# A change to a kernel

A Trainium2 kernel in Tile. Each change is traced through the code before it is run; then its result is given, and at the end why.

## The inputs

From the reference program:

~~~python
D_MODEL = 1024
BATCH = 1
SEQ = 2048
DEPTH = 1
GRID_W = 64
F32 = jnp.float32
EPS = 1e-6
HY_WIDTH = D_MODEL // 4
NA_HEAD_DIM = 64
NA_WIDTH = D_MODEL // 2
NA_HEADS = NA_WIDTH // NA_HEAD_DIM
POOL_WIDTH = D_MODEL // 4
POOL_WINDOWS = (2, 4, 8, 16)
POOL_GROUPS = len(POOL_WINDOWS)
POOL_GROUP_DIM = POOL_WIDTH // POOL_GROUPS
IN_WIDTH = 3 * HY_WIDTH + 3 * NA_WIDTH + POOL_WIDTH
SHORT_CONV = 3
FILTER_EMB = 33
FILTER_BANDS = (FILTER_EMB - 1) // 2
FILTER_HIDDEN = 64
DECAY_FAST = 0.3
DECAY_SLOW = 1.5
DECAY_TARGET = 1e-2
NA_KH_MAX = 8
NA_KW = 16
N_EXPERTS = 16
EC_CAPACITY = 2
EXPERT_FF = 2 * D_MODEL
kernel_name = 'hybrid_hyena_natten_pool_ecmoe_encoder'
_drawn_inputs = setup_inputs
def setup_inputs(seed: int = 0) -> dict:
    key = jax.random.key(seed)
    ks = jax.random.split(key, 24)
    n = lambda k, s, sc: jax.random.normal(k, s, F32) * sc
    gain = lambda k, s: 1.0 + 0.02 * jax.random.normal(k, s, F32)
    L_ = DEPTH
    return {
        'x': jax.random.normal(ks[0], (BATCH, SEQ, D_MODEL), F32),
        'norm1_g': gain(ks[1], (L_, D_MODEL)),
        'w_in': n(ks[2], (L_, D_MODEL, IN_WIDTH), D_MODEL ** -0.5),
        'hy_short_w': n(ks[3], (L_, SHORT_CONV, 3 * HY_WIDTH), SHORT_CONV ** -0.5),
        'hy_short_b': n(ks[4], (L_, 3 * HY_WIDTH), 0.02),
        'hy_f_w1': n(ks[5], (L_, FILTER_EMB, FILTER_HIDDEN), FILTER_EMB ** -0.5),
        'hy_f_b1': n(ks[6], (L_, FILTER_HIDDEN), 0.02),
        'hy_f_w2': n(ks[7], (L_, FILTER_HIDDEN, FILTER_HIDDEN), FILTER_HIDDEN ** -0.5),
        'hy_f_b2': n(ks[8], (L_, FILTER_HIDDEN), 0.02),
        'hy_f_wout': n(ks[9], (L_, FILTER_HIDDEN, 2 * HY_WIDTH), FILTER_HIDDEN ** -0.5),
        'hy_f_freq': gain(ks[10], (L_, FILTER_HIDDEN)),
        'hy_skip': n(ks[11], (L_, HY_WIDTH), 1.0),
        'na_rpb': n(ks[12], (L_, NA_HEADS, 2 * NA_KH_MAX - 1, 2 * NA_KW - 1), 0.02),
        'pool_w': n(ks[13], (L_, POOL_GROUPS, POOL_GROUP_DIM, POOL_GROUP_DIM), POOL_GROUP_DIM ** -0.5),
        'pool_scale': 1.0 + 0.1 * jax.random.normal(ks[14], (L_, POOL_WIDTH), F32),
        'mix_norm_g': gain(ks[15], (L_, D_MODEL)),
        'w_out': n(ks[16], (L_, D_MODEL, D_MODEL), D_MODEL ** -0.5),
        'norm2_g': gain(ks[17], (L_, D_MODEL)),
        'w_router': n(ks[18], (L_, D_MODEL, N_EXPERTS), D_MODEL ** -0.5),
        'w_gate': n(ks[19], (L_, N_EXPERTS, D_MODEL, EXPERT_FF), D_MODEL ** -0.5),
        'w_up': n(ks[20], (L_, N_EXPERTS, D_MODEL, EXPERT_FF), D_MODEL ** -0.5),
        'w_down': n(ks[21], (L_, N_EXPERTS, EXPERT_FF, D_MODEL), EXPERT_FF ** -0.5),
        'final_g': gain(ks[22], (D_MODEL,)),
    }
def setup_inputs(seed=0):
    import zlib
    import numpy as np
    out = dict(_drawn_inputs(seed))
    spreads = {}
    factors = {'hy_short_b': 3.504,
     'hy_f_b1': 3.81,
     'hy_f_b2': 3.735,
     'hy_f_freq': 4.953,
     'na_rpb': 4.748,
     'mix_norm_g': 3.292,
     'norm2_g': 4.972,
     'final_g': 2.827}
    for name, (base, spread) in spreads.items():
        noise = np.random.default_rng([zlib.crc32(name.encode()), seed]).standard_normal(out[name].shape)
        drawn = base * np.exp(spread * noise) if base else spread * noise
        out[name] = __import__('jax').numpy.asarray(drawn.astype(out[name].dtype))
    for name, factor in factors.items():
        out[name] = (out[name] * factor).astype(out[name].dtype)
    return out
~~~

## The kernel

This version passes the check below. Parts that the changes do not touch are left out, as marked.

~~~python
import contextlib
import itertools
import math
import numpy as np
import concourse.bass as bass
import concourse.tile as tile
from concourse import mybir
F = mybir.dt.float32
R = mybir.dt.float32r
BF = mybir.dt.bfloat16
I32 = mybir.dt.int32
U32 = mybir.dt.uint32
AF = mybir.ActivationFunctionType
OP = mybir.AluOpType
AX = mybir.AxisListType
PSUM = bass.MemoryType.PSUM
DRAM = bass.MemoryType.DRAM
L = 2048
D = 1024
EPS = 1e-6
NE = 16
CAP = 256
FF = 2048
BIG = 1.0e30
MAGIC = 12582912.0
TWO_PI_BELOW = 6.283185
def _consts():
# ... lines 28 to 42 left out
        inv[:, 1, :, a, :] = -np.sin(tt) * (2.0 / 4096.0)
    alt = 1.0 - 2.0 * (n1 % 2)
    fwd[:, :, 0, 0, 1] = alt[:, None]
    inv[0, 1, :, 0, :] = alt[None, :] * (2.0 / 4096.0)
    c["dft_f"] = np.ascontiguousarray(fwd.reshape(128, 16, 2, 128)).astype(np.float32)
    c["dft_i"] = np.ascontiguousarray(inv.reshape(128, 16, 2, 128)).astype(np.float32)
    k2 = np.arange(16)
    ph = 2.0 * np.pi * ((n2[:, None] * k2[None, :]) % 16) / 16.0
    cs, sn = np.cos(ph), np.sin(ph)
    ph32 = 2.0 * np.pi * ((n2[:, None] * (1 + 2 * k2[None, :])) % 32) / 32.0
    c32, s32 = np.cos(ph32), np.sin(ph32)
    z = np.zeros((4, 2, 16, 2, 4, 16))
    zw = np.zeros_like(z)
    iv = np.zeros((2, 4, 16, 4, 2, 16))
    for s in range(4):
        z[s, 0, :, 0, s, :] = cs
        z[s, 1, :, 0, s, :] = sn
        z[s, 0, :, 1, s, :] = -sn
        z[s, 1, :, 1, s, :] = cs
        zw[s, :, :, 0, s, :] = -z[s, :, :, 1, s, :]
        zw[s, :, :, 1, s, :] = z[s, :, :, 0, s, :]
        iv[0, s, :, s, 0, :] = cs.T
        iv[1, s, :, s, 0, :] = -sn.T
        iv[0, s, :, s, 1, :] = sn.T
        iv[1, s, :, s, 1, :] = cs.T
    z0, zw0, iv0 = z.copy(), zw.copy(), iv.copy()
    z0[0] = 0.0
    zw0[0] = 0.0
    iv0[:, 0] = 0.0
    alt2 = 1.0 - 2.0 * (n2 % 2)
    z0[0, 0, :, 0, 0, 0] = 1.0
    z0[0, 0, :, 1, 0, 0] = alt2
    iv0[0, 0, 0, 0, 0, :] = 0.5
    iv0[1, 0, 0, 0, 0, :] = 0.5 * alt2
    for q in range(1, 8):
        z0[0, 0, :, 0, 0, q] = cs[:, q]
        z0[0, 0, :, 1, 0, q] = -sn[:, q]
        zw0[0, 0, :, 0, 0, q] = sn[:, q]
        zw0[0, 0, :, 1, 0, q] = cs[:, q]
        iv0[0, 0, q, 0, 0, :] = cs[:, q]
        iv0[1, 0, q, 0, 0, :] = -sn[:, q]
    for q in range(8):
        z0[0, 1, :, 0, 0, 8 + q] = c32[:, q]
        z0[0, 1, :, 1, 0, 8 + q] = -s32[:, q]
        zw0[0, 1, :, 0, 0, 8 + q] = s32[:, q]
        zw0[0, 1, :, 1, 0, 8 + q] = c32[:, q]
        iv0[0, 0, 8 + q, 0, 1, :] = c32[:, q]
        iv0[1, 0, 8 + q, 0, 1, :] = -s32[:, q]
    mats = [m.reshape(128, 128) for m in (z, zw, iv, z0, zw0, iv0)]
    c["dft_2"] = np.ascontiguousarray(np.stack(mats, axis=1)).astype(np.float32)
    f32 = np.float32
    t = np.linspace(0.0, 1.0, L, dtype=f32)[:, None]
    ang = (f32(2.0 * math.pi) * np.arange(L, dtype=f32)[:, None] / f32(L)).astype(f32)
    fb = np.linspace(1e-4, 15, 16, dtype=f32)[None, :]
    arg = (fb * ang).astype(f32)
    z = np.concatenate([t, np.cos(arg), -np.sin(arg)], axis=-1).astype(f32)
    rev = np.zeros(L, dtype=np.int64)
    rev[1:] = L - np.arange(1, L)
    c["feat"] = np.ascontiguousarray(np.stack([z.T, z[rev].T], axis=1))
    deltas = np.abs(np.linspace(math.log(1e-2) / 0.3, math.log(1e-2) / 1.5, 256, dtype=f32))
    dec = np.exp((-t * deltas).astype(f32)).astype(f32)
    decr = dec[rev].copy()
    decr[0] = 0.0
    dd = np.stack([dec.reshape(128, 16, 256), decr.reshape(128, 16, 256)], axis=2)
    c["decay"] = np.ascontiguousarray(dd)
    wr = np.zeros((128, 2), f32)
    edge = np.zeros((128, 2, 16), f32)
    for g, w in enumerate((2, 4, 8, 16)):
        rows = slice((g % 2) * 64, (g % 2) * 64 + 64)
        wr[rows, g // 2] = 1.0 / w
        for q in range(16):
            tt = q if q < 8 else L - 16 + q
            cnt = min(L, tt + w // 2) - max(0, tt - w // 2)
            edge[rows, g // 2, q] = f32(1.0) / f32(cnt)
    c["pool_e"] = np.concatenate([wr, edge.reshape(128, 32)], axis=1)
    p = np.arange(128)
    c["same_e"] = (p[:, None] % 16 == p[None, :] % 16).astype(f32)
    c["prev_e"] = ((p[:, None] % 16 == p[None, :] % 16) & (p[:, None] // 16 < p[None, :] // 16)).astype(f32)
    c["iota"] = np.tile(np.arange(256, dtype=f32)[None], (128, 1))
# ... lines 122 to 126 left out
def _layouts(a):
    f = np.zeros((128, 451), np.float32)
    f[0:33, 0:64] = a["hy_f_w1"][0]
    for h in range(2):
        r = slice(h * 64, h * 64 + 64)
        f[r, 64 + h * 64:128 + h * 64] = a["hy_f_w2"][0]
        f[r, 192:448] = a["hy_f_wout"][0][:, h * 256:h * 256 + 256]
        for q, n in enumerate(("hy_f_b1", "hy_f_b2", "hy_f_freq")):
            f[r, 448 + q] = a[n][0]
    g = np.zeros((128, 258), np.float32)
    for k in range(4):
        r = (k % 2) * 64
        g[r:r + 64, (k // 2) * 128 + r:(k // 2) * 128 + r + 64] = a["pool_w"][0][k]
    g[:, 256:258] = a["pool_scale"][0].reshape(2, 128).T
    h = np.zeros((128, 26), np.float32)
    h[:, 0:18] = a["hy_short_w"][0].reshape(3, 6, 128).transpose(2, 1, 0).reshape(128, 18)
    h[:, 18:24] = a["hy_short_b"][0].reshape(6, 128).T
    h[:, 24:26] = a["hy_skip"][0].reshape(2, 128).T
    rpb = a["na_rpb"][0][:, ::-1, ::-1].reshape(2, 4, 15, 31).transpose(0, 2, 1, 3)
    return {"par_f": f, "par_p": g, "par_h": h, "rpb_r": np.ascontiguousarray(rpb).reshape(120, 31)}
def _bc(ap, n, rows=128):
    return bass.AP(tensor=ap.tensor, offset=ap.offset, ap=[[0, rows], [1, n]])
class Trunk:
    def __init__(self, tc, i, o, c):
        self.tc, self.nc, self.i, self.o, self.c = tc, tc.nc, i, o, c
        self.n = 0
    def name(self, s):
        self.n += 1
        return f"{s}_{self.n}"
    def sb(self, pool, shape, tag, dt=F, bufs=None):
        kw = {} if bufs is None else {"bufs": bufs}
        return pool.tile(list(shape), dt, tag=tag, name=self.name(tag), **kw)
    def bank(self, tag, shape=(128, 512)):
        pool, bufs = self.psb[tag]
        return pool.tile(list(shape), F, tag=tag, name=self.name(tag), bufs=bufs)
    def rms(self, pool, ss, n, w):
        a = self.sb(pool, [128, w], f"rms_a{w}", bufs=2)
        self.nc.gpsimd.tensor_scalar(a, ss, 1.0 / n, EPS, op0=OP.mult, op1=OP.add)
        r = self.sb(pool, [128, w], f"rms_r{w}", bufs=2)
        self.nc.gpsimd.tensor_tensor(r, a, self.mhalf[:, 0:w], op=OP.pow)
        self.mark = self.nc.cur_bb.bb.instructions[-1]
        return r
    def split(self, hi, lo, src):
        self.nc.scalar.activation(hi, src, AF.Copy)
        self.nc.vector.tensor_tensor(lo, src, hi.bitcast(F), op=OP.subtract)
    def mm3(self, out, lh, ll, rh, rl, start, stop):
        mm = self.nc.tensor.matmul
        mm(out, lhsT=lh, rhs=rh, start=start, stop=False)
        mm(out, lhsT=lh, rhs=rl, start=False, stop=False)
        mm(out, lhsT=ll, rhs=rh, start=False, stop=stop)
    def proj(self, pool, half):
        nc, i = self.nc, self.i
        x = i["x"].rearrange("b s d -> (b s) d")
        w_in = i["w_in"][0].rearrange("(c p) n -> p c n", p=128)
        if half == 0:
            self.g1 = self.sb(pool, [128, D], "g1", bufs=1)
        hh, hl = [], []
        for ch in range(2):
            chunk = half * 2 + ch
            th = self.sb(pool, [128, 8, 512], "hT_h", R, bufs=2)
            tl = self.sb(pool, [128, 8, 512], "hT_l", R, bufs=2)
            for t in range(4):
                xt = self.sb(pool, [128, D], "x1", bufs=3)
                nc.sync.dma_start(xt, x[(chunk * 4 + t) * 128:(chunk * 4 + t + 1) * 128])
                if chunk + t == 0:
                    nc.sync.dma_start(self.g1, _bc(i["norm1_g"], D))
                sq = self.sb(pool, [128, D], "sq1", BF, bufs=1)
                ss = self.sb(pool, [128, 1], "ss1", bufs=3)
                nc.scalar.activation(sq, xt, AF.Square, accum_out=ss)
                rs = self.rms(pool, ss, D, 1)
                nc.vector.scalar_tensor_tensor(xt, xt, rs, self.g1, op0=OP.mult, op1=OP.mult)
                for q in range(2):
                    pt = self.bank("tp")
                    for d in range(4):
                        dd = q * 4 + d
                        nc.tensor.transpose(pt[:, d * 128:(d + 1) * 128], xt[:, dd * 128:(dd + 1) * 128], self.ident)
                    pv = pt.rearrange("p (d t) -> p d t", d=4)
                    self.split(th[:, q * 4:q * 4 + 4, t * 128:(t + 1) * 128],
                               tl[:, q * 4:q * 4 + 4, t * 128:(t + 1) * 128], pv)
            hh.append(th)
            hl.append(tl)
        for s in (9, 0, 1, 2, 5, 6, 7, 8, 3, 4):
            if s == 3:
                rows = slice(half * 16, half * 16 + 16)
                for k, (c0, k0, nk) in enumerate(self.CB):
                    nc.gpsimd.dma_start(self.Vc[k][rows], self.Vd.rearrange("(r c) n -> r c n", c=64)[rows, k0:k0 + nk])
            wh, wl = [], []
            for q in range(2):
                raw = self.sb(pool, [128, 4, 256], "w1_r", bufs=2)
                nc.sync.dma_start(raw, w_in[:, q * 4:q * 4 + 4, s * 256:(s + 1) * 256])
                h = self.sb(pool, [128, 4, 256], "w1_h", R, bufs=4)
                l = self.sb(pool, [128, 4, 256], "w1_l", R, bufs=4)
                self.split(h, l, raw)
                wh += [h[:, d] for d in range(4)]
                wl += [l[:, d] for d in range(4)]
            for ch in range(2):
                chunk = half * 2 + ch
                for m in range(2):
                    pt = self.bank("mm")
                    if s in (7, 8):
                        for t2 in range(2):
                            sl = slice((m * 2 + t2) * 128, (m * 2 + t2 + 1) * 128)
                            for d in range(8):
                                self.mm3(pt[:, t2 * 256:(t2 + 1) * 256], hh[ch][:, d, sl], hl[ch][:, d, sl],
                                         wh[d], wl[d], d == 0, d == 7)
                        ev = self.sb(pool, [128, 2, 256], "e2", bufs=6)
                        nc.scalar.activation(ev, pt.rearrange("p (a b) -> p a b", a=2), AF.Copy)
                        t0 = (chunk * 4 + m * 2) * 128
                        dst = self.Vd[t0:t0 + 256, (s - 7) * 256:(s - 6) * 256]
                        nc.scalar.dma_start(dst.rearrange("(a p) n -> p a n", p=128), ev)
                        yield s
                        continue
                    for d in range(8):
                        self.mm3(pt, wh[d][:, m * 128:(m + 1) * 128], wl[d][:, m * 128:(m + 1) * 128],
                                 hh[ch][:, d, :], hl[ch][:, d, :], d == 0, d == 7)
                    tok = slice(chunk * 512, chunk * 512 + 512)
                    if s in (3, 4):
# ... lines 244 to 251 left out
                        for eng, dst, src in ((nc.scalar, self.QHd, qh), (nc.gpsimd, self.QLd, ql)):
                            eng.dma_start(dst[r0:r0 + 128, tok].bitcast(F), src.rearrange("p b r c -> p (b r c)").bitcast(F))
                    elif s in (5, 6):
                        kh = self.sb(pool, [128, 512], "e2", R, bufs=6)
                        kl = self.sb(pool, [128, 512], "e2", R, bufs=6)
                        self.split(kh, kl, pt)
                        r0 = (s - 5) * 256 + m * 128
                        nc.scalar.dma_start(self.KHd[r0:r0 + 128, tok].bitcast(F), kh.bitcast(F))
                        nc.gpsimd.dma_start(self.KLd[r0:r0 + 128, tok].bitcast(F), kl.bitcast(F))
                    else:
                        ev = self.sb(pool, [128, 512], "e2", bufs=6)
                        nc.scalar.activation(ev, pt, AF.Copy)
                        r0 = (s if s < 3 else 3) * 256 + m * 128
                        nc.scalar.dma_start(self.Ud[r0:r0 + 128, tok], ev)
                    yield s
    def filt(self, pool):
        nc, i, c = self.nc, self.i, self.c
        sb = lambda shape, tag, dt=F, bufs=1: self.sb(pool, shape, tag, dt, bufs)
        t2 = lambda shape=(128, 512): sb(shape, "t2", F, 8)
        t4 = lambda shape: sb(shape, "t4", F, 5)
        pf = sb([128, 451], "f_par")
        nc.gpsimd.dma_start(pf, c["par_f"])
        nc.gpsimd.dma_start(self.d2, c["dft_2"])
        w1, w2, wo = pf[0:33, 0:64], pf[:, 64:192], pf[:, 192:448]
        par = sb([128, 4], "fpar")
        nc.vector.tensor_copy(par[:, 0:3], pf[:, 448:451])
        nc.vector.tensor_scalar(par[:, 3:4], par[:, 2:3], 1.0 / (2.0 * math.pi), None, op0=OP.mult)
        def sine(out, src, b):
            u, k, r = t2(), t2(), t2()
            nc.vector.tensor_scalar(u, src, par[:, b:b + 1], par[:, 3:4], op0=OP.add, op1=OP.mult)
            nc.vector.tensor_scalar(k, u, MAGIC, None, op0=OP.add)
            nc.vector.scalar_tensor_tensor(r, k, MAGIC, u, op0=OP.subtract, op1=OP.subtract, reverse1=True)
            nc.scalar.activation(out, r, AF.Sin, scale=TWO_PI_BELOW)
# ... lines 285 to 321 left out
        for g4 in range(8):
# ... lines 323 to 334 left out
    def to_groups(self, ev, dst, a, n0, pa):
        self.nc.scalar.activation(ev, pa, AF.Copy)
        v = dst.rearrange("(a g) (r n) c -> a (g r) n c", a=2, n=16)
        self.nc.scalar.dma_start(v[a, :, n0:n0 + 2, :], ev)
    def hyena(self, pool):
        nc, i, c = self.nc, self.i, self.c
        sb = lambda shape, tag, dt=F, bufs=1: self.sb(pool, shape, tag, dt, bufs)
        t2 = lambda: sb([128, 2, 256], "t2", F, 4)
        t4 = lambda shape: sb(shape, "t4", F, 5)
        ph = sb([128, 26], "hy_par")
        nc.gpsimd.dma_start(ph, c["par_h"])
        sw = ph[:, 0:18].rearrange("p (t k) -> p t k", k=3)
        sbias, skip = ph[:, 18:24], ph[:, 24:26]
        N = 1024
        def conv(t, y, part):
            u = t4([128, N + 2])
            a = part * N
            lo, hi = max(a - 1, 0), min(a + N + 1, L)
            if part == 0:
                nc.gpsimd.memset(u[:, 0:1], 0.0)
            else:
                nc.gpsimd.memset(u[:, N + 1:N + 2], 0.0)
            nc.gpsimd.dma_start(u[:, lo - a + 1:hi - a + 1], self.Ud[t * 128:(t + 1) * 128, lo:hi])
            nc.scalar.activation(y, u[:, 1:N + 1], AF.Identity, scale=sw[:, t, 1:2], bias=sbias[:, t:t + 1])
            nc.vector.scalar_tensor_tensor(y, u[:, 0:N], sw[:, t, 0:1], y, op0=OP.mult, op1=OP.add)
            nc.vector.scalar_tensor_tensor(y, u[:, 2:N + 2], sw[:, t, 2:3], y, op0=OP.mult, op1=OP.add)
        zs = [sb([128, L], f"hy_z{h}") for h in range(2)]
        zt = [sb([128, 8, 256], "hy_zt", F, 2) for q in range(2)]
        for h in range(2):
            z = zs[h]
            for part in range(2):
                zp = z[:, part * N:part * N + N]
                x1 = t4([128, N])
                conv(2 + h, x1, part)
                conv(4 + h, zp, part)
# ... lines 370 to 372 left out
            for q in range(4):
                pt = self.bank("fl", (128, 4, 128))
                for e in range(4):
                    nc.tensor.transpose(pt[:, e, :], zv[:, q * 4 + e, :], self.ident)
                nc.scalar.activation(zt[q // 2][:, (q % 2) * 4:(q % 2) * 4 + 4, h * 128:h * 128 + 128], pt, AF.Copy)
            yield
        for q in range(8):
# ... lines 380 to 382 left out
            for a in range(2):
                pa = self.bank("fl", (128, 2, 256))
                for e in range(2):
                    nn = n0 + e
                    nc.tensor.matmul(pa[:, e, :], lhsT=fm[:, e, a, :], rhs=zt[nn // 8][:, nn % 8, :], start=True, stop=True)
                self.to_groups(t2(), self.Zd, a, n0, pa)
            yield
        for g4 in range(8):
            gr = slice(g4 * 4, g4 * 4 + 4)
            at = t4([128, 4, 256])
            nc.gpsimd.dma_start(at, self.Zd[gr].rearrange("g p n -> p g n"))
            h1 = t4([128, 4, 256])
            h2 = t4([128, 4, 256])
            src = self.Hd[gr].rearrange("g p n -> p g n")
            nc.gpsimd.dma_start(h1[0:64], src[0:64])
            if g4:
                nc.gpsimd.dma_start(h1[64:128], src[0:64])
            else:
                nc.gpsimd.dma_start(h1[64:128, 1:4], src[0:64, 1:4])
                nc.gpsimd.dma_start(h1[65:128, 0], src[1:64, 0])
                nc.gpsimd.dma_start(h1[64:65, 0], src[64:65, 0])
            for q in range(2):
                nc.gpsimd.dma_start(h2[q * 64:q * 64 + 64], src[64:128])
            for g2 in range(2):
                gs = slice(g2 * 2, g2 * 2 + 2)
                pz = self.bank("fl", (128, 2, 256))
                for e in range(2):
                    k = 3 if g4 * 4 + g2 * 2 + e == 0 else 0
                    nc.tensor.matmul(pz[:, e, :], lhsT=self.d2[:, k, :], rhs=at[:, g2 * 2 + e, :], start=True, stop=True)
                y1 = t2()
                nc.vector.tensor_tensor(y1, pz, h1[:, gs], op=OP.mult)
                pw = self.bank("fl", (128, 2, 256))
                for e in range(2):
                    k = 3 if g4 * 4 + g2 * 2 + e == 0 else 0
                    nc.tensor.matmul(pw[:, e, :], lhsT=self.d2[:, k + 1, :], rhs=at[:, g2 * 2 + e, :], start=True, stop=True)
                y2 = t2()
                nc.vector.tensor_tensor(y2, pw, h2[:, gs], op=OP.mult)
                nc.vector.tensor_tensor(y1, y1, y2, op=OP.add)
                pb = self.bank("fl", (128, 2, 256))
                for e in range(2):
                    k = 5 if g4 * 4 + g2 * 2 + e == 0 else 2
                    nc.tensor.matmul(pb[:, e, :], lhsT=self.d2[:, k, :], rhs=y1[:, e, :], start=True, stop=True)
                bt = t2()
                nc.scalar.activation(bt, pb, AF.Copy)
                g0 = g4 * 4 + g2 * 2
                nc.scalar.dma_start(self.Bd[g0:g0 + 2].rearrange("g p n -> p g n"), bt)
                yield
        x0 = []
        for h in range(2):
            x = sb([128, L], "hy_zt", F, 2)
            for part in range(2):
                conv(h, x[:, part * N:part * N + N], part)
            x0.append(x)
            yield
        bv = self.Bd.rearrange("(a g) (r n) c -> (g r) a n c", a=2, n=16)
        for q in range(8):
            gi = sb([128, 2, 2, 128], "f_dft", F, 2)
            nc.gpsimd.dma_start(gi, c["dft_i"][:, q * 2:q * 2 + 2])
            bt = t4([128, 2, 2, 256])
            nc.gpsimd.dma_start(bt, bv[:, :, q * 2:q * 2 + 2, :])
            py = self.bank("fl", (128, 2, 2, 128))
            for h in range(2):
                for e in range(2):
                    for a in range(2):
                        nc.tensor.matmul(py[:, h, e, :], lhsT=bt[:, a, e, h * 128:h * 128 + 128], rhs=gi[:, e, a, :],
                                         start=a == 0, stop=a == 1)
            for h in range(2):
                zv = zs[h].rearrange("p (a b) -> p b a", b=16)[:, q * 2:q * 2 + 2, :]
                nc.vector.scalar_tensor_tensor(zv, zv, skip[:, h:h + 1], py[:, h], op0=OP.mult, op1=OP.add)
            yield
        for h in range(2):
            nc.gpsimd.tensor_tensor(x0[h], x0[h], zs[h], op=OP.mult)
            nc.gpsimd.dma_start(self.Yhd[h * 128:(h + 1) * 128, :], x0[h])
            yield
    def pooling(self, pool):
        nc, i, c = self.nc, self.i, self.c
        sb = lambda shape, tag, dt=F, bufs=1: self.sb(pool, shape, tag, dt, bufs)
        pp_ = sb([128, 258], "po_par")
        nc.gpsimd.dma_start(pp_, c["par_p"])
        pw = pp_[:, 0:256].rearrange("p (h n) -> p h n", h=2)
        scale = pp_[:, 256:258]
        pe = sb([128, 34], "po_e")
        nc.gpsimd.dma_start(pe, c["pool_e"])
        wr = pe[:, 0:2]
        we = pe[:, 2:34].rearrange("p (h n) -> p h n", h=2)
        N = 512
        W = N + 16
        add = lambda o, a, b: nc.vector.tensor_tensor(o, a, b, op=OP.add)
        for q in range(4):
            for h in range(2):
                u = sb([128, W], "po_u", F, 2)
                lo, hi = max(q * N - 8, 0), min(q * N + N + 8, L)
                if q == 0:
                    nc.gpsimd.memset(u[:, 0:8], 0.0)
                if q == 3:
                    nc.gpsimd.memset(u[:, W - 8:W], 0.0)
                nc.gpsimd.dma_start(u[:, lo - q * N + 8:hi - q * N + 8], self.Ud[768 + h * 128:768 + (h + 1) * 128, lo:hi])
                a = sb([128, W], "po_a", F, 2)
                b = sb([128, W], "po_b", F, 2)
                add(a[:, 1:W], u[:, 0:W - 1], u[:, 1:W])
                if h == 0:
                    nc.gpsimd.tensor_copy(b[0:64, 8:N + 8], a[0:64, 8:N + 8])
                    add(b[64:128, 8:N + 8], a[64:128, 7:N + 7], a[64:128, 9:N + 9])
                else:
                    add(b[:, 2:W - 1], a[:, 1:W - 2], a[:, 3:W])
                    add(a[:, 4:W - 3], b[:, 2:W - 5], b[:, 6:W - 1])
                    nc.gpsimd.tensor_copy(b[0:64, 8:N + 8], a[0:64, 8:N + 8])
                    add(b[64:128, 8:N + 8], a[64:128, 4:N + 4], a[64:128, 12:N + 12])
                d = sb([128, N], "po_d", F, 2)
                nc.vector.scalar_tensor_tensor(d, b[:, 8:N + 8], wr[:, h:h + 1], u[:, 8:N + 8], op0=OP.mult, op1=OP.subtract)
                if q in (0, 3):
                    p = 0 if q == 0 else N - 8
                    e = sb([128, 8], "po_t", F, 2)
                    nc.vector.tensor_tensor(e, b[:, 8 + p:16 + p], we[:, h, (8 if p else 0):(16 if p else 8)], op=OP.mult)
                    nc.vector.tensor_tensor(d[:, p:p + 8], e, u[:, 8 + p:16 + p], op=OP.subtract)
                pp = self.bank("fl")
                nc.tensor.matmul(pp, lhsT=pw[:, h, :], rhs=d, start=True, stop=True)
                y = sb([128, N], "po_y", F, 2)
                nc.scalar.activation(y, pp, AF.Copy, scale=scale[:, h:h + 1])
                nc.scalar.dma_start(self.Ypd[h * 128:(h + 1) * 128, q * N:(q + 1) * N], y)
                yield
    CB = ((0, 0, 24), (16, 8, 32), (32, 24, 32), (48, 40, 24))
    RB = ((0, 0, 11), (8, 4, 15), (16, 12, 15), (24, 20, 12))
    def bias_tables(self, pool):
        nc = self.nc
        big = self.sb(pool, [128, 704], "t4", bufs=5)
        nc.gpsimd.memset(big, BIG)
        neg = self.sb(pool, [120, 31], "b_n")
        nc.sync.dma_start(neg, self.c["rpb_r"])
        nc.gpsimd.tensor_scalar(neg, neg, -1.0, None, op0=OP.mult)
        nc.sync.dma_start(self.Nd, neg)
        cols = (((0, 9, 8, 0, 0, 1), (9, 7, 7, -1, 8, 0)), ((0, 16, 16, -1, 8, 0),), ((0, 9, 8, -1, 8, 0), (9, 7, 0, 0, 9, 1)))
        for k, cb in enumerate((0, 1, 3)):
            nk = self.CB[cb][2]
            nc.sync.dma_start(self.Cd[k].rearrange("q (x r) c -> (q x) (r c)", x=8), big[:, 0:15 * nk])
            yield
            for h in range(2):
                dst = self.Ce[k].rearrange("v q (x r) -> (v q x) r", x=4)[h * 512:h * 512 + 512]
                nc.sync.dma_start(dst.rearrange("(p x) r -> p x r", x=4),
                                  big[:, None, 0:22 * nk].to_broadcast([128, 4, 22 * nk]))
                yield
        for k, cb in enumerate((0, 1, 3)):
            nk = self.CB[cb][2]
            dst, src = self.Cd[k], self.Nd
            for q0, n, w, ws, d, ds in cols[k]:
                nc.sync.dma_start(
                    bass.AP(tensor=dst.tensor, offset=dst.offset + q0 * 120 * nk + w, ap=[[120 * nk + ws, n], [nk, 120], [1, 16]]),
                    bass.AP(tensor=src.tensor, offset=src.offset + d, ap=[[ds, n], [31, 120], [1, 16]]))
            yield
        for k, cb in enumerate((0, 1, 3)):
            nk = self.CB[cb][2]
            src = self.Cd[k]
            nc.sync.dma_start(self.Ce[k][:, :, 28 * nk:60 * nk],
                              bass.AP(tensor=src.tensor, offset=src.offset, ap=[[4 * nk, 8], [60 * nk, 32], [1, 32 * nk]]))
            yield
    def load_bias(self, tb, hg, rb, cb):
        k = (0, 1, 1, 2)[cb]
        nkr, nk = self.RB[rb][2], self.CB[cb][2]
        src = self.Ce[k]
        parts = (((0, 5, 0, 1, 0, 0), (5, 3, 4, 0, 1, 1)), ((0, 8, 4, 0, 0, 1),), ((0, 8, 4, 0, 0, 1),),
                 ((0, 5, 4, 0, 0, 1), (5, 3, 5, 1, 4, 0)))[rb]
        for q0, n, v, vs, a, as_ in parts:
            self.nc.sync.dma_start(
                tb[q0 * 16:(q0 + n) * 16, 0:4 * nkr * nk],
                bass.AP(tensor=src.tensor, offset=src.offset + (v * 32 + hg) * 88 * nk + (15 - nkr + a) * 4 * nk,
                        ap=[[vs * 32 * 88 * nk + as_ * 4 * nk, n], [2 * 88 * nk, 16], [1, 4 * nkr * nk]]))
    def attention(self, kpool, get_pool):
        nc = self.nc
        kb = lambda shape, tag, dt=F, bufs=1: self.sb(kpool, shape, tag, dt, bufs)
        sb = lambda shape, tag, dt=F, bufs=1: self.sb(pool, shape, tag, dt, bufs)
        kst = kb([128, 4, L], "at_k", R)
        pool = mark = None
# ... lines 555 to 655 left out
        sb = lambda shape, tag, dt=F, bufs=1: self.sb(pool, shape, tag, dt, bufs)
        gm = sb([128, 8], "wo_gm")
        nc.gpsimd.dma_start(gm, i["mix_norm_g"][0].rearrange("(c p) -> p c", p=128))
        wh = sb([128, 8, D], "wo_h", R)
        wl = sb([128, 8, D], "wo_l", R)
# ... lines 661 to 679 left out
        sb = lambda shape, tag, dt=F, bufs=1: self.sb(pool, shape, tag, dt, bufs)
# ... lines 681 to 683 left out
        g2 = sb([128, D], "wo_g")
        nc.scalar.dma_start(g2, _bc(i["norm2_g"][0], D))
        wh, wl = self.wo
# ... lines 687 to 770 left out
        sb = lambda shape, tag, dt=F, bufs=1: self.sb(pool, shape, tag, dt, bufs)
# ... lines 772 to 832 left out
        sb = lambda shape, tag, dt=F, bufs=1: self.sb(pool, shape, tag, dt, bufs)
# ... lines 834 to 847 left out
        def weights(src):
            raw = sb(list(src.shape), "mo_raw", F, 3)
            nc.sync.dma_start(raw, src)
            h = sb(list(src.shape), "mo_wh", R, 3)
            l = sb(list(src.shape), "mo_wl", R, 3)
            self.split(h, l, raw)
            return h, l
# ... lines 855 to 942 left out
    def final_norm(self, pool, y, x, gf):
        ss = self.sb(pool, [128, 1], "fn_ss", bufs=2)
        self.nc.scalar.activation(y, x, AF.Square, accum_out=ss)
        rs = self.rms(pool, ss, D, 1)
        self.nc.vector.scalar_tensor_tensor(y, x, rs, gf, op0=OP.mult, op1=OP.mult)
    def final_all(self, pool, gf, out):
        for t in range(16):
            rows = slice(t * 128, t * 128 + 128)
            x = self.sb(pool, [128, D], "mo_xa", bufs=2)
            self.nc.sync.dma_start(x, self.Acc[rows])
            y = self.sb(pool, [128, D], "mo_y", bufs=2)
            self.final_norm(pool, y, x, gf)
            self.nc.sync.dma_start(out[rows], y)
    def run(self, stages=("all",), dbg=None):
        tc, nc = self.tc, self.nc
        from contextlib import ExitStack
        with ExitStack() as st:
            pool = lambda name, **k: st.enter_context(tc.tile_pool(name=name, bufs=1, **k))
            dr = pool("dram", space=DRAM)
            cp = pool("consts")
            dt = lambda n, s, d=F: dr.tile(list(s), d, name=n)
            self.Ud = dt("Ud", [1024, L])
            self.Vd = dt("Vd", [L, 512])
            self.Vc = [dt(f"Vc{k}", [32, cb[2], 512]) for k, cb in enumerate(self.CB)]
            self.QHd, self.QLd, self.KHd, self.KLd = [dt(n, [512, L], R) for n in ("QHd", "QLd", "KHd", "KLd")]
            self.Fd, self.Hd, self.Zd, self.Bd = [dt(n, [32, 128, 256]) for n in ("Fd", "Hd", "Zd", "Bd")]
            self.Yhd, self.Ypd = [dt(n, [256, L]) for n in ("Yhd", "Ypd")]
            self.Yad = dt("Yad", [512, L])
            self.Cd = [dt(f"Cd{k}", [16, 120, n]) for k, n in enumerate((24, 32, 24))]
            self.Nd = dt("Nd", [120, 31])
            self.Acc = dt("Acc", [L, D])
            self.Hr = dt("Hr", [L, D + NE])
            self.ident = cp.tile([128, 128], F, name="ident")
            nc.sync.dma_start(self.ident, self.c["ident"])
            self.ones = cp.tile([128, 1], F, name="ones")
            nc.vector.memset(self.ones, 1.0)
            self.mhalf = cp.tile([128, 16], F, name="mhalf")
            nc.vector.memset(self.mhalf, -0.5)
            self.aff = cp.tile([128, 256], F, name="aff")
            self.slot = cp.tile([128, 256], F, name="slot")
            self.d2 = cp.tile([128, 6, 128], F, name="d2")
            self.Ce = [dt(f"Ce{k}", [8, 32, 88 * n]) for k, n in enumerate((24, 32, 24))]
            def psum(name, **bufs):
                p = tc.alloc_tile_pool(name=name, bufs=1, space=PSUM, reuse_waits="tile")
                self.psb.update({k: (p, v) for k, v in bufs.items()})
                return p
            def sbuf(name, side):
                return tc.alloc_tile_pool(name=name, bufs=1, side=side, reuse_waits="tile")
            def steps(gen, n=None):
                for _ in gen:
                    if n is not None:
                        n -= 1
                        if n == 0:
                            return True
                return False
            self.psb = {}
            left, right = "left", "right"
            psf = psum("psum_f", fl=2)
            psa = psum("psum_a", mm=4, tp=2)
            proj = sbuf("proj", left)
            fpool = sbuf("filt", right)
            side = itertools.chain(self.filt(fpool), self.bias_tables(fpool))
            mark = None
            for _ in self.proj(proj, 0):
                mark = mark or self.mark
                with tc.issue_after(mark):
                    steps(side, 1)
            steps(side)
            fpool.release()
            side = hy = at = kpool = None
            for s in self.proj(proj, 1):
                if s == 0 and side is None:
                    ppool = sbuf("pool", right)
                    side = self.pooling(ppool)
                if s < 3:
                    steps(side, 1)
                elif s == 5 and hy is None:
                    steps(side)
                    ppool.release()
                    hpool = sbuf("hyena", right)
                    hy = self.hyena(hpool)
                if hy is not None and kpool is None and not steps(hy, 3):
                    hpool.release()
                    kpool = sbuf("attnk", right)
            psa.release()
            psf.release()
            psa = psum("psum_b", s=3, tp=3, o=2)
            pools = {}
            def left_pools():
                proj.release()
                pools["wo"] = sbuf("wo", left)
                pools["attn"] = sbuf("attn", left)
                return pools["attn"]
            at = self.attention(kpool, left_pools)
            n = 0
            for _ in at:
                n += 1
                if n == 2:
                    wo = self.load_wo(pools["wo"])
                elif n > 2 and n % 6 == 0:
                    with tc.issue_after(self.mark_act), tc.issue_after(self.mark_dve):
                        steps(wo, 1)
            steps(wo)
            psa.release()
            kpool.release()
            pools["attn"].release()
            psa = psum("psum_c", mm=4, tp=2, s=1, o=1)
            opool = sbuf("outp", right)
            steps(self.out_proj(opool))
            opool.release()
            pools["wo"].release()
            tpool = sbuf("topk", right)
            self.top_tokens(tpool)
            psa.release()
            psa = psum("psum_d", mm=6, tp=2)
            epool = sbuf("moe", left)
            self.experts(epool)
            epool.release()
            tpool.release()
            psa.release()
_INS = ["x", "norm1_g", "w_in", "hy_short_w", "hy_short_b", "hy_f_w1", "hy_f_b1", "hy_f_w2", "hy_f_b2",
        "hy_f_wout", "hy_f_freq", "hy_skip", "na_rpb", "pool_w", "pool_scale", "mix_norm_g", "w_out",
        "norm2_g", "w_router", "w_gate", "w_up", "w_down", "final_g"]
def kernel(**inputs):
    import concourse.bacc as _bacc
    import concourse.tile as _tile
    from concourse.bass_utils import run_bass_kernel_spmd as _run
    nc = _bacc.Bacc("TRN2", target_bir_lowering=False, num_devices=1)
    arrays, i, c = {}, {}, {}
    for n in _INS:
        a = np.ascontiguousarray(inputs[n])
        arrays[f"in_{n}"] = a
        i[n] = nc.dram_tensor(f"in_{n}", a.shape, mybir.dt.from_np(a.dtype), kind="ExternalInput").ap()
    arrays.update({f"c_{n}": a for n, a in (_consts() | _layouts(inputs)).items()})
    for n in [n[2:] for n in arrays if n.startswith("c_")]:
        a = arrays[f"c_{n}"]
        c[n] = nc.dram_tensor(f"c_{n}", a.shape, mybir.dt.from_np(a.dtype), kind="ExternalInput").ap()
    o = nc.dram_tensor("out_0", (1, L, D), F, kind="ExternalOutput").ap()
# ... lines 1081 to 1085 left out
~~~

## The check

Each version is built for the chip and then run in the instruction-level simulator with its race detector on. The run must end, and the outputs must be finite and agree with the reference within bounds. A version can fail by a data race, a semaphore race, a deadlock, NaN or inf, wrong values, a read of memory that it has not written, or a refusal by the build. The simulator fills memory that was never written with NaN and refuses most reads of bytes that still belong to an earlier tile. Tile gives a tile its slot at its first write; tiles of one tag take their slots in the order in which the code first writes them, while other ready work may be reordered; a deadlock over slots is found when the kernel is built.

## Change 1, to the kernel above

~~~diff
--- before.py
+++ after.py
@@ -52,22 +52,18 @@
     ph32 = 2.0 * np.pi * ((n2[:, None] * (1 + 2 * k2[None, :])) % 32) / 32.0
     c32, s32 = np.cos(ph32), np.sin(ph32)
     z = np.zeros((4, 2, 16, 2, 4, 16))
-    zw = np.zeros_like(z)
     iv = np.zeros((2, 4, 16, 4, 2, 16))
     for s in range(4):
         z[s, 0, :, 0, s, :] = cs
         z[s, 1, :, 0, s, :] = sn
         z[s, 0, :, 1, s, :] = -sn
         z[s, 1, :, 1, s, :] = cs
-        zw[s, :, :, 0, s, :] = -z[s, :, :, 1, s, :]
-        zw[s, :, :, 1, s, :] = z[s, :, :, 0, s, :]
         iv[0, s, :, s, 0, :] = cs.T
         iv[1, s, :, s, 0, :] = -sn.T
         iv[0, s, :, s, 1, :] = sn.T
         iv[1, s, :, s, 1, :] = cs.T
-    z0, zw0, iv0 = z.copy(), zw.copy(), iv.copy()
+    z0, iv0 = z.copy(), iv.copy()
     z0[0] = 0.0
-    zw0[0] = 0.0
     iv0[:, 0] = 0.0
     alt2 = 1.0 - 2.0 * (n2 % 2)
     z0[0, 0, :, 0, 0, 0] = 1.0
@@ -77,18 +73,17 @@
     for q in range(1, 8):
         z0[0, 0, :, 0, 0, q] = cs[:, q]
         z0[0, 0, :, 1, 0, q] = -sn[:, q]
-        zw0[0, 0, :, 0, 0, q] = sn[:, q]
-        zw0[0, 0, :, 1, 0, q] = cs[:, q]
         iv0[0, 0, q, 0, 0, :] = cs[:, q]
         iv0[1, 0, q, 0, 0, :] = -sn[:, q]
     for q in range(8):
         z0[0, 1, :, 0, 0, 8 + q] = c32[:, q]
         z0[0, 1, :, 1, 0, 8 + q] = -s32[:, q]
-        zw0[0, 1, :, 0, 0, 8 + q] = s32[:, q]
-        zw0[0, 1, :, 1, 0, 8 + q] = c32[:, q]
         iv0[0, 0, 8 + q, 0, 1, :] = c32[:, q]
         iv0[1, 0, 8 + q, 0, 1, :] = -s32[:, q]
-    mats = [m.reshape(128, 128) for m in (z, zw, iv, z0, zw0, iv0)]
+    iw = np.stack([iv[1], -iv[0]])
+    iw0 = np.stack([iv0[1], -iv0[0]])
+    iw0[:, 0, 0] = 0.0
+    mats = [m.reshape(128, 128) for m in (z, iw, iv, z0, iw0, iv0)]
     c["dft_2"] = np.ascontiguousarray(np.stack(mats, axis=1)).astype(np.float32)
     f32 = np.float32
     t = np.linspace(0.0, 1.0, L, dtype=f32)[:, None]
@@ -205,22 +200,26 @@
                                tl[:, q * 4:q * 4 + 4, t * 128:(t + 1) * 128], pv)
             hh.append(th)
             hl.append(tl)
-        for s in (9, 0, 1, 2, 5, 6, 7, 8, 3, 4):
-            if s == 3:
+        for group in ((0, 1), (2,), (9, 7), (8, 5), (6, 3), (4,)) if half else ((0, 1), (2, 9), (5, 7), (8, 6), (3, 4)):
+            if 3 in group:
                 rows = slice(half * 16, half * 16 + 16)
                 for k, (c0, k0, nk) in enumerate(self.CB):
                     nc.gpsimd.dma_start(self.Vc[k][rows], self.Vd.rearrange("(r c) n -> r c n", c=64)[rows, k0:k0 + nk])
-            wh, wl = [], []
-            for q in range(2):
-                raw = self.sb(pool, [128, 4, 256], "w1_r", bufs=2)
-                nc.sync.dma_start(raw, w_in[:, q * 4:q * 4 + 4, s * 256:(s + 1) * 256])
-                h = self.sb(pool, [128, 4, 256], "w1_h", R, bufs=4)
-                l = self.sb(pool, [128, 4, 256], "w1_l", R, bufs=4)
-                self.split(h, l, raw)
-                wh += [h[:, d] for d in range(4)]
-                wl += [l[:, d] for d in range(4)]
-            for ch in range(2):
+            w = {}
+            for s in group:
+                wh, wl = [], []
+                for q in range(2):
+                    raw = self.sb(pool, [128, 4, 256], "w1_r", bufs=2)
+                    nc.sync.dma_start(raw, w_in[:, q * 4:q * 4 + 4, s * 256:(s + 1) * 256])
+                    h = self.sb(pool, [128, 4, 256], "w1_h", R, bufs=4)
+                    l = self.sb(pool, [128, 4, 256], "w1_l", R, bufs=4)
+                    self.split(h, l, raw)
+                    wh += [h[:, d] for d in range(4)]
+                    wl += [l[:, d] for d in range(4)]
+                w[s] = wh, wl
+            for ch, s in itertools.product(range(2), group):
                 chunk = half * 2 + ch
+                wh, wl = w[s]
                 for m in range(2):
                     pt = self.bank("mm")
                     if s in (7, 8):
@@ -394,34 +393,30 @@
             h1 = t4([128, 4, 256])
             h2 = t4([128, 4, 256])
             src = self.Hd[gr].rearrange("g p n -> p g n")
-            nc.gpsimd.dma_start(h1[0:64], src[0:64])
+            nc.sync.dma_start(h1[0:64], src[0:64])
             if g4:
-                nc.gpsimd.dma_start(h1[64:128], src[0:64])
+                nc.sync.dma_start(h1[64:128], src[0:64])
             else:
-                nc.gpsimd.dma_start(h1[64:128, 1:4], src[0:64, 1:4])
-                nc.gpsimd.dma_start(h1[65:128, 0], src[1:64, 0])
-                nc.gpsimd.dma_start(h1[64:65, 0], src[64:65, 0])
+                nc.sync.dma_start(h1[64:128, 1:4], src[0:64, 1:4])
+                nc.sync.dma_start(h1[65:128, 0], src[1:64, 0])
+                nc.sync.dma_start(h1[64:65, 0], src[64:65, 0])
             for q in range(2):
-                nc.gpsimd.dma_start(h2[q * 64:q * 64 + 64], src[64:128])
+                nc.sync.dma_start(h2[q * 64:q * 64 + 64], src[64:128])
             for g2 in range(2):
                 gs = slice(g2 * 2, g2 * 2 + 2)
+                first = [g4 * 4 + g2 * 2 + e == 0 for e in range(2)]
                 pz = self.bank("fl", (128, 2, 256))
                 for e in range(2):
-                    k = 3 if g4 * 4 + g2 * 2 + e == 0 else 0
-                    nc.tensor.matmul(pz[:, e, :], lhsT=self.d2[:, k, :], rhs=at[:, g2 * 2 + e, :], start=True, stop=True)
-                y1 = t2()
+                    nc.tensor.matmul(pz[:, e, :], lhsT=self.d2[:, 3 if first[e] else 0, :], rhs=at[:, g2 * 2 + e, :],
+                                     start=True, stop=True)
+                y1, y2 = t2(), t2()
                 nc.vector.tensor_tensor(y1, pz, h1[:, gs], op=OP.mult)
-                pw = self.bank("fl", (128, 2, 256))
+                nc.vector.tensor_tensor(y2, pz, h2[:, gs], op=OP.mult)
+                pb = self.bank("tp", (128, 2, 256))
                 for e in range(2):
-                    k = 3 if g4 * 4 + g2 * 2 + e == 0 else 0
-                    nc.tensor.matmul(pw[:, e, :], lhsT=self.d2[:, k + 1, :], rhs=at[:, g2 * 2 + e, :], start=True, stop=True)
-                y2 = t2()
-                nc.vector.tensor_tensor(y2, pw, h2[:, gs], op=OP.mult)
-                nc.vector.tensor_tensor(y1, y1, y2, op=OP.add)
-                pb = self.bank("fl", (128, 2, 256))
-                for e in range(2):
-                    k = 5 if g4 * 4 + g2 * 2 + e == 0 else 2
-                    nc.tensor.matmul(pb[:, e, :], lhsT=self.d2[:, k, :], rhs=y1[:, e, :], start=True, stop=True)
+                    k = 4 if first[e] else 1
+                    nc.tensor.matmul(pb[:, e, :], lhsT=self.d2[:, k + 1, :], rhs=y1[:, e, :], start=True, stop=False)
+                    nc.tensor.matmul(pb[:, e, :], lhsT=self.d2[:, k, :], rhs=y2[:, e, :], start=False, stop=True)
                 bt = t2()
                 nc.scalar.activation(bt, pb, AF.Copy)
                 g0 = g4 * 4 + g2 * 2
@@ -457,6 +452,8 @@
     def pooling(self, pool):
         nc, i, c = self.nc, self.i, self.c
         sb = lambda shape, tag, dt=F, bufs=1: self.sb(pool, shape, tag, dt, bufs)
+        t2 = lambda shape: sb(shape, "t2", F, 4)
+        t4 = lambda shape: sb(shape, "t4", F, 5)
         pp_ = sb([128, 258], "po_par")
         nc.gpsimd.dma_start(pp_, c["par_p"])
         pw = pp_[:, 0:256].rearrange("p (h n) -> p h n", h=2)
@@ -470,15 +467,15 @@
         add = lambda o, a, b: nc.vector.tensor_tensor(o, a, b, op=OP.add)
         for q in range(4):
             for h in range(2):
-                u = sb([128, W], "po_u", F, 2)
+                u = t4([128, W])
                 lo, hi = max(q * N - 8, 0), min(q * N + N + 8, L)
                 if q == 0:
                     nc.gpsimd.memset(u[:, 0:8], 0.0)
                 if q == 3:
                     nc.gpsimd.memset(u[:, W - 8:W], 0.0)
                 nc.gpsimd.dma_start(u[:, lo - q * N + 8:hi - q * N + 8], self.Ud[768 + h * 128:768 + (h + 1) * 128, lo:hi])
-                a = sb([128, W], "po_a", F, 2)
-                b = sb([128, W], "po_b", F, 2)
+                a = t4([128, W])
+                b = t4([128, W])
                 add(a[:, 1:W], u[:, 0:W - 1], u[:, 1:W])
                 if h == 0:
                     nc.gpsimd.tensor_copy(b[0:64, 8:N + 8], a[0:64, 8:N + 8])
@@ -488,7 +485,7 @@
                     add(a[:, 4:W - 3], b[:, 2:W - 5], b[:, 6:W - 1])
                     nc.gpsimd.tensor_copy(b[0:64, 8:N + 8], a[0:64, 8:N + 8])
                     add(b[64:128, 8:N + 8], a[64:128, 4:N + 4], a[64:128, 12:N + 12])
-                d = sb([128, N], "po_d", F, 2)
+                d = t2([128, N])
                 nc.vector.scalar_tensor_tensor(d, b[:, 8:N + 8], wr[:, h:h + 1], u[:, 8:N + 8], op0=OP.mult, op1=OP.subtract)
                 if q in (0, 3):
                     p = 0 if q == 0 else N - 8
@@ -497,7 +494,7 @@
                     nc.vector.tensor_tensor(d[:, p:p + 8], e, u[:, 8 + p:16 + p], op=OP.subtract)
                 pp = self.bank("fl")
                 nc.tensor.matmul(pp, lhsT=pw[:, h, :], rhs=d, start=True, stop=True)
-                y = sb([128, N], "po_y", F, 2)
+                y = t2([128, N])
                 nc.scalar.activation(y, pp, AF.Copy, scale=scale[:, h:h + 1])
                 nc.scalar.dma_start(self.Ypd[h * 128:(h + 1) * 128, q * N:(q + 1) * N], y)
                 yield
@@ -1001,26 +998,22 @@
             psa = psum("psum_a", mm=4, tp=2)
             proj = sbuf("proj", left)
             fpool = sbuf("filt", right)
-            side = itertools.chain(self.filt(fpool), self.bias_tables(fpool))
+            side, bias = self.filt(fpool), self.bias_tables(fpool)
             mark = None
-            for _ in self.proj(proj, 0):
+            for n, _ in enumerate(self.proj(proj, 0)):
                 mark = mark or self.mark
                 with tc.issue_after(mark):
                     steps(side, 1)
+                    if n % 2:
+                        steps(bias, 1)
             steps(side)
+            steps(bias)
             fpool.release()
-            side = hy = at = kpool = None
+            hy = at = kpool = None
             for s in self.proj(proj, 1):
-                if s == 0 and side is None:
-                    ppool = sbuf("pool", right)
-                    side = self.pooling(ppool)
-                if s < 3:
-                    steps(side, 1)
-                elif s == 5 and hy is None:
-                    steps(side)
-                    ppool.release()
+                if s == 9 and hy is None:
                     hpool = sbuf("hyena", right)
-                    hy = self.hyena(hpool)
+                    hy = itertools.chain(self.hyena(hpool), self.pooling(hpool))
                 if hy is not None and kpool is None and not steps(hy, 3):
                     hpool.release()
                     kpool = sbuf("attnk", right)
~~~

### Trace

1. Hunks in order.
   - `_consts`: `zw`/`zw0` go; `iw`, `iw0` come. `dft_2` keeps shape 128×6×128, with slots z, iw, iv, z0, iw0, iv0.
   - `proj`: the column blocks `s` run in groups of one or two, with a dictionary `w`. Tags `w1_r` (2), `w1_h` and `w1_l` (4) keep their counts.
   - `hyena`: `h1`/`h2` loads move to `nc.sync`. `pw` goes; `pb` takes tag `tp` and accumulates two matmuls. `y2` is made from `pz`.
   - `pooling`: `u`, `a`, `b` move to tag `t4` (5), and `d`, `y` to `t2` (4).
   - `run`: `bias` is stepped on odd `n` beside `filt`; `hyena` starts at `s == 9`, chained with `pooling` in `hpool`.

2. Is the new algebra the old one? Old: real part zr·hr − zi·hi, imaginary part zi·hr + zr·hi, then `iv`. With `h2` holding hi in both halves, `y2` = [zr·hi, zi·hi]. The output needs coefficient `iv[1]` on zr·hi and `-iv[0]` on zi·hi. `iw = np.stack([iv[1], -iv[0]])` is that. The rows of `iv` are (2,4,16), matching the output columns (2,4,16) of `z`.

3. Special group. Old `zw0[0]` was zeroed and refilled for q = 1..7 and 8..15: `sn` = −(−sn), then `cs`; `s32`, `c32` likewise. So the rotation holds there. Column q = 0 stayed zero, so DC and Nyquist took no cross term. `iw0[:, 0, 0] = 0.0` zeroes rows 0 and 64, exactly those. Blocks s = 1..3 of `zw0` were copies of `zw`, also the rotation. The values agree.

4. Slot indices. `k = 4 if first[e] else 1`; `k + 1` = 5 or 2 is iv0 or iv, fed `y1`; `k` = iw0 or iw, fed `y2`. `pz` uses 3 or 0, as before. Whether `filt` reads slot 1 or 4 is in left-out lines, so that is not judged.

5. PSUM accumulation in `pb`. Order: e=0 start, e=0 add, e=1 start, e=1 add. The Trainium skill's PSUM page states that `first_mm` clears the bits, not the data, over the whole 2 KiB bank. Does e=1's start hurt e=0? Its group is already complete, so its data stays; e=1's add then finds its own bits set. Matmuls run in program order on TensorE, and both write one tile in one bank. (128,2,256) fp32 is 2048 B, one bank.

6. `tp` bank life. At hyena time `psb["tp"]` is psum_a's, two slots. All 8×4 transposes of half 1 are written before the first yield, so `pb` tiles come after them in tag order. `psa.release()` follows the whole loop. The banks total fl 2 + mm 4 + tp 2 = 8, unchanged.

7. VectorE operands: `y1` and `y2` each read one PSUM input (`pz`) and one SBUF input; the two-PSUM-input fault does not arise.

8. Weight slots. Group (0,1) writes 2 h and 2 l tiles per `s`, so 4 and 4, which fills 4 slots. Could the group need a fifth? No: the raw loop ends before the matmuls, and the next group's first tile waits only for those matmuls. `w1_r` with 2 slots is freed by each `split`. Last trip (4,): two tiles. `wh, wl = w[s]` selects the right weights under `itertools.product`.

9. Coverage. Half 0: 0,1,2,9,5,7,8,6,3,4. Half 1: 0,1,2,9,7,8,5,6,3,4. Each has ten. The `Vc` copy at `3 in group` reads Vd rows of this half; 7 and 8 precede group (3,4) in half 0 and (6,3) in half 1. Every row is written in an earlier trip.

10. Does hyena read Ud too early? `conv` reads t = 0..5, rows 0..767, from s = 0,1,2. In half 1 these precede (9,7), and half 0 wrote its tokens. So at the first `s == 9` yield all writers are traced.

11. Does pooling read s = 9 rows too early? Hyena yields 6+8+16+2+8+2 = 42. Three per trip puts step 43, pooling's first, in trip 15. The s = 9 yields are trips 1, 2, 5, 6 of group (9,7). Rows 768..1023 are all traced by trip 6. Total steps 50: trip 17 takes steps 49 and 50 and meets the end, so `hpool` is released and `kpool` made; 28 trips are available.

12. Slots in `hpool`. The g4 loop holds `at`, `h1`, `h2` of 5 `t4`; the next group's third waits on readers that need no `t4`. `t2`: `y1`, `y2`, `bt`; the fifth waits for `y1`, freed by matmuls whose result needs only slot `bt`, earlier in order. Pooling: `u`, `a`, `b` then two of the next; the sixth can take the slot of the first `a`, freed before `d`. No circle.

13. Unwritten bytes after tag sharing? q=0: memset 0:8 and DMA 8:528. q=3: DMA 0:520 (1528..2048) and memset 520:528. Middle q=1: all 528. `a` is written 1:528 and read from 1 or later; `b` read 8:520, inside its writes. Sub-slices for h=1: `a[12:N+12]` ends at 524, and `a[4:W-3]` at 525. Closed.

14. `h1` for g4 = 0: 0:64 all groups; 64:128 groups 1:4; 65:128 and 64:65 of group 0. All bytes are written, with Hd tracked as a DRAM tile; the move to sync changes the issuer only, and Tile's semaphores follow the tile.

15. `big` among `filt`'s `t4` tiles. `big` gets a slot at n = 1. Could it block `filt` for ever? Its readers are sync stores of the first nine bias steps, none depending on `filt`, so it frees itself. If it waits for a `filt` tile, that tile needs at most five live together, already granted in order. Fifteen bias steps fit in 20 odd trips; `steps(bias)` precedes `fpool.release()`. The tables' writes to Cd, Nd, Ce keep their own order.

16. Space, padded to 32 B per partition. proj: g1 4096 + hT 65536 + x1 12288 + sq1 2048 + w1 40960 + e2 12288 + small 224 = 137440. hpool: 128 + 16384 + 16384 + t4 5×4128 = 20640 + t2 8192 + f_dft 4096 + pooling 1056+160+64 = 67104. consts 5728. Sum 210272, against about 208 KiB, about 212,800: about 2,500 B remain. Left-out lines of `proj` could add a tag; the printed ones fit.

17. Forecast: no fault met. The riskiest new access is the two-matmul accumulation in `pb`, closed by finishing e=0 before e=1's start; the thinnest margin is the SBUF total. A pass is expected.

Verdict before the run: it passes the check (chance of passing: 86 in 100).

### Result

The version passed the check.

## Why change 1 passed

A near version produced NaN or inf:

~~~text
NonfiniteError: Ud_60 has 65536 nan elements, 49.951219512195124%
~~~

From that version to this one:

~~~diff
--- before.py
+++ after.py
@@ -201,11 +201,11 @@
             hh.append(th)
             hl.append(tl)
-        for pair in ((0, 1), (2, 9), (5, 6), (7, 8), (3, 4)):
-            if pair[0] == 3:
+        for group in ((0, 1), (2,), (9, 7), (8, 5), (6, 3), (4,)) if half else ((0, 1), (2, 9), (5, 7), (8, 6), (3, 4)):
+            if 3 in group:
                 rows = slice(half * 16, half * 16 + 16)
                 for k, (c0, k0, nk) in enumerate(self.CB):
                     nc.gpsimd.dma_start(self.Vc[k][rows], self.Vd.rearrange("(r c) n -> r c n", c=64)[rows, k0:k0 + nk])
             w = {}
-            for s in pair:
+            for s in group:
                 wh, wl = [], []
                 for q in range(2):
@@ -218,5 +218,5 @@
                     wl += [l[:, d] for d in range(4)]
                 w[s] = wh, wl
-            for ch, s in itertools.product(range(2), pair):
+            for ch, s in itertools.product(range(2), group):
                 chunk = half * 2 + ch
                 wh, wl = w[s]
~~~

The easiest place to break is the first hyena trip, run at the first `s == 9` yield. In its second step, `conv(4 + h, zp, part)` with h = 0 and part = 1 reads Ud rows 512..639, tokens 1023..2047, which only `s == 2` writes.

The near version put 2 and 9 in one pair in both halves. `itertools.product(range(2), ...)` then gives (ch 0, s 2), (ch 0, s 9), (ch 1, s 2), (ch 1, s 9). At the first `s == 9` of half 1, chunk 3 of `s == 2`, tokens 1536..2047, was not yet traced. Each of 128 rows lacked 512 of 1025 elements: 65536 of 131200, or 49.9512 %, exactly the message's count and percentage. The message names Ud, not the instruction; this read fits both numbers.

The half-1 list `((0, 1), (2,), (9, 7), ...` closes it: group `(2,)` finishes both chunks before any `s == 9` yield. Half 0 keeps `(2, 9)` harmlessly, because no hyena is created there.

The deciding rule comes from the code and the message: a read traced before its writer has nothing to wait for and finds unwritten bytes. The chip was not run.

The trace in hindsight. The forecast was right. Step 10 decided it: all writers of `s` = 0, 1, 2 precede group `(9, 7)` in half 1.

Step 6 is false in "All 8×4 transposes of half 1": 2 chunks × 4 × 2 banks × 4 is 64 transposes, in 16 `tp` tiles. Step 13 is false in "`b` read 8:520": for h = 1, `b[:, 2:W - 5]` and `b[:, 6:W - 1]` read 2:527, which `b[:, 2:W - 1]` writes. Neither alters its conclusion.

The 50 steps, trip 17, the 28 trips and the 210272 bytes recount correctly. The pass settles the space doubt over left-out `proj` lines. Step 15's "at most five live together" rested on left-out `filt` lines.

To carry over. When a loop that writes a DRAM buffer is regrouped and a consumer generator starts on one of its yields, list the yields in traced order and check that every chunk the consumer's first steps read is written before that yield.
